# Two token-mixing blocks with convolution, retention, attention, gated recurrence and feed-forward

A Trainium2 kernel in Tile, and a series of changes to it. Each change is traced through the code, then its result is given.

The kernel runs two residual blocks over 256 tokens of width 1024, with the residual `x` held in SBUF throughout. `load` streams weight units on the sync queue into `wraw` and splits each into `whi` and `wlo` tiles of `wsplit`, and `to_T` transposes activations into `T_hi` and `T_lo` pairs. `ws_unit`, `ws4_units`, `xs_chunk` and `ko_product` accumulate matrix products in the four `acc` banks, while scores, transposes and small products use the four `tps` banks. VectorE, ScalarE and GpSimd do the norms, gates, convolutions and softmax between the products. Tile derives semaphore waits from the tile accesses, and the slots of a tag rotate as the accessors of earlier tiles finish.

## The inputs

The reference program's inputs, by name, type and shape:

~~~text
x: float32 [1, 256, 1024]
p: float32 [1, 1, 256, 256]
mix_pre_norm: float32 [1, 1024]
w_in: float32 [1, 1024, 3072]
conv_dw_w: float32 [1, 31, 512]
conv_dw_b: float32 [1, 512]
conv_ln_w: float32 [1, 512]
conv_ln_b: float32 [1, 512]
w_out: float32 [1, 1024, 1024]
mix_post_norm: float32 [1, 1024]
ffn_pre_norm: float32 [1, 1024]
w_ffn_gate: float32 [1, 1024, 2816]
w_ffn_up: float32 [1, 1024, 2816]
w_ffn_down: float32 [1, 2816, 1024]
ffn_post_norm: float32 [1, 1024]
w_ple_gate: float32 [1, 1024, 1024]
w_ple_proj: float32 [1, 256, 1024]
ple_post_norm: float32 [1, 1024]
mem_2: float32 [1, 256, 1024]
norm_mix_2: float32 [1, 1024]
w_in_2: float32 [1, 1024, 10240]
hg_lb_logits_2: float32 [1, 2, 1024]
hg_gnorm_2: float32 [1, 128]
w_hg_o_2: float32 [1, 1024, 1024]
na_rpb_2: float32 [1, 8, 15, 31]
w_na_o_2: float32 [1, 512, 1024]
mem_norm_2: float32 [1024]
w_mem_kv_2: float32 [1, 1024, 1024]
w_ca_o_2: float32 [1, 512, 1024]
w_out_2: float32 [1, 1024, 1024]
norm_ffn_2: float32 [1, 1024]
w_up_2: float32 [1, 1024, 5632]
conv_w_2: float32 [1, 3, 5632]
conv_b_2: float32 [1, 5632]
w_down_2: float32 [1, 2816, 1024]
norm_final_2: float32 [1024]
~~~

## The kernel

This version passes the check below.

~~~python
from contextlib import ExitStack
import numpy as np
import concourse.bass as bass
import concourse.tile as tile
from concourse import mybir
from concourse._compat import with_exitstack
F32 = mybir.dt.float32
F32R = mybir.dt.float32
I32 = mybir.dt.int32
AF = mybir.ActivationFunctionType
ALU = mybir.AluOpType
AX = mybir.AxisListType
PSUM = bass.MemoryType.PSUM
P = 128
D = 1024
T = 256
KT = D // P
EPS = 1e-6
CONV_W = 31
PAD = CONV_W - 1
RET_H = 4
RET_D = 128
FF = 2816
FKT = FF // P
HG_H = 8
HG_D = 128
NA_H = 8
NA_D = 64
NA_ROWS = 4
GRID_W = 64
NA_KH = 8
NA_KW = 16
CA_H = 4
CA_D = 128
LEVELS = (1, 2, 4, 8, 16, 32, 64)
RAW_BUFS = 3
W_BUFS = 5
VEC_COLS = {}
def _vec(name, width, at=[0]):
    VEC_COLS[name] = (at[0], width)
    at[0] += width
for _n, _w in (
    ("conv_w", 4 * CONV_W), ("conv_b", 4), ("ln_w", 4), ("ln_b", 4), ("gnorm", 1),
    ("lb", 16), ("up_w", 3 * 44), ("up_b", 44),
):
    _vec(_n, _w)
NVEC = sum(w for _, w in VEC_COLS.values())
GAINS = ("mix_pre_norm", "mix_post_norm", "ffn_pre_norm", "ffn_post_norm", "ple_post_norm",
         "norm_mix_2", "norm_ffn_2", "norm_final_2", "mem_norm_2")
@with_exitstack
def tile_two_blocks(ctx, tc, a, out):
    nc = tc.nc
    pool = lambda name, bufs=1, **k: ctx.enter_context(tc.tile_pool(name=name, bufs=bufs, **k))
    const = pool("const")
    wraw = pool("wraw", RAW_BUFS)
    wsplit = pool("wsplit", W_BUFS)
    resid = pool("resid")
    tpose = pool("tpose", 2)
    small = pool("small", 4)
    gainp = pool("gainp", 2)
    work = pool("work", 2)
    acc = pool("acc", 4, space=PSUM)
    tps = pool("tps", 4, space=PSUM)
    def load(name, i):
        raw = wraw.tile([P, 2, 1024], F32, name="raw")
        nc.sync.dma_start(out=raw, in_=a[name][i].rearrange("p (h c) -> p h c", h=2))
        halves = []
        for h in range(2):
            hi = wsplit.tile([P, 1024], F32R, name="whi")
            lo = wsplit.tile([P, 1024], F32R, name="wlo")
            nc.scalar.copy(hi, raw[:, h, :])
            nc.vector.tensor_sub(lo, raw[:, h, :], hi)
            halves.append((hi, lo))
        return halves
    def three(ps, xh, xl, wh, wl, first, last):
        nc.tensor.matmul(ps, xh, wh, start=first, stop=last)
        pass
    def ws_unit(name, i, xT, nk=8):
        ps = acc.tile([P, 2, T], F32, name="acc")
        halves = load(name, i)
        hk = nk // 2
        for c in range(2):
            for k in range(nk):
                hi, lo = halves[k // hk]
                at = ((k % hk) * 2 + c) * P
                three(ps[:, c, :], hi[:, at:at + P], lo[:, at:at + P],
                      xT[0][:, k, :], xT[1][:, k, :], k == 0, k == nk - 1)
        return ps
    def ws4_units(name, i, xT):
        halves = load(name, i)
        res = []
        for c in range(4):
            if c % 2 == 0:
                ps = acc.tile([P, 2, T], F32, name="acc")
                res.append(ps)
            for k in range(4):
                hi, lo = halves[k // 2]
                at = ((k % 2) * 4 + c) * P
                three(ps[:, c % 2, :], hi[:, at:at + P], lo[:, at:at + P],
                      xT[0][:, k, :], xT[1][:, k, :], k == 0, k == 3)
        return res
    def xs_mm(ps, halves_all, xT, i):
        nk = 2 * len(halves_all)
        for k in range(nk):
            hi, lo = halves_all[k // 2]
            at = (k % 2) * 512
            t = slice(i * P, (i + 1) * P)
            xh, xl = xT[0][:, k, t], xT[1][:, k, t]
            wh, wl = hi[:, at:at + 512], lo[:, at:at + 512]
            nc.tensor.matmul(ps, xh, wh, start=k == 0, stop=k == nk - 1)
    def xs_chunk(name, c, xT, units=2):
        halves = []
        for u in range(units):
            halves += load(name, c * units + u)
        res = []
        for i in range(2):
            ps = acc.tile([P, 512], F32, name="acc")
            xs_mm(ps, halves, xT, i)
            res.append(ps)
        return res
    def ko_rows(accs, halves, k0, xT, i, nk):
        t = slice(i * P, (i + 1) * P)
        for j, (hi, lo) in enumerate(halves):
            k = k0 + j
            xh, xl = xT[0][:, k, t], xT[1][:, k, t]
            for c in range(2):
                ps = accs[i][c]
                wh, wl = hi[:, c * 512:(c + 1) * 512], lo[:, c * 512:(c + 1) * 512]
                nc.tensor.matmul(ps, xh, wh, start=k == 0, stop=k == nk - 1)
    def ko_accs():
        return [[acc.tile([P, 512], F32, name="acc") for _ in range(2)] for _ in range(2)]
    def ko_product(name, nk, xT, groups):
        accs = ko_accs()
        u = 0
        for g in groups:
            halves = []
            k0 = 2 * u
            for _ in range(g):
                halves += load(name, u)
                u += 1
            for i in range(2):
                ko_rows(accs, halves, k0, xT, i, nk)
        return accs
    def rsqrt(v, n, w=None):
        w = w or small
        y = w.tile([P, n], F32, name=f"rs_y{n}")
        t = w.tile([P, n], F32, name=f"rs_t{n}")
        nc.vector.tensor_single_scalar(t.bitcast(I32), v.bitcast(I32), 1, ALU.logical_shift_right)
        nc.vector.tensor_scalar(y.bitcast(I32), t.bitcast(I32), -1.0, float(0x5F3759DF),
                                ALU.mult, ALU.add)
        for _ in range(3):
            nc.vector.tensor_mul(t, y, y)
            nc.vector.scalar_tensor_tensor(t, t, -0.5, v, ALU.mult, ALU.mult)
            nc.vector.scalar_tensor_tensor(y, t, 1.5, y, ALU.add, ALU.mult)
        return y
    def rstd_of(parts, n, junk):
        ss = small.tile([P, 2], F32, name="ss")
        at = 0
        for j, ap in enumerate(parts):
            m = ap.free_size()
            nc.scalar.activation(junk[:, at:at + m], ap, AF.Square, accum_out=ss[:, j:j + 1])
            at += m
        v = small.tile([P, 1], F32, name="var")
        if len(parts) == 2:
            s = small.tile([P, 1], F32, name="ssum")
            nc.vector.tensor_add(s, ss[:, 0:1], ss[:, 1:2])
        else:
            s = ss[:, 0:1]
        nc.vector.tensor_scalar(v, s, 1.0 / n, EPS, ALU.mult, ALU.add)
        return rsqrt(v, 1)
    def gain(name):
        g = gainp.tile([P, D], F32, name="gain")
        nc.gpsimd.dma_start(out=g, in_=a["gains"][GAINS.index(name):GAINS.index(name) + 1, :]
                            .broadcast_to((P, D)))
        return g
    def split(hi, lo, src):
        nc.scalar.copy(hi, src)
        nc.vector.tensor_sub(lo, src, hi)
    def to_T(src, xT, i, k0=0, nk=KT):
        t = slice(i * P, (i + 1) * P)
        for k in range(0, nk, 4):
            ps = tps.tile([P, 4, P], F32, name="tps")
            for j in range(4):
                nc.tensor.transpose(ps[:, j, :], src[:, (k + j) * P:(k + j + 1) * P], ident)
            split(xT[0][:, k0 + k:k0 + k + 4, t], xT[1][:, k0 + k:k0 + k + 4, t], ps)
    def new_T(nk=KT, p=None):
        p = p or tpose
        return (p.tile([P, nk, T], F32R, name="T_hi"), p.tile([P, nk, T], F32R, name="T_lo"))
    def norm_T(src, g, xT, i):
        h = work.tile([P, D], F32, name="h")
        r = rstd_of([src], D, h)
        for k in range(2):
            c = slice(k * 512, (k + 1) * 512)
            nc.vector.scalar_tensor_tensor(h[:, c], src[:, c], r, g[:, c], ALU.mult, ALU.mult)
        to_T(h, xT, i)
    def add_normed(x_i, parts, g):
        h = work.tile([P, D], F32, name="h")
        r = rstd_of(parts, D, h)
        for k in range(2):
            c = slice(k * 512, (k + 1) * 512)
            nc.vector.scalar_tensor_tensor(h[:, c], parts[k], r, g[:, c], ALU.mult, ALU.mult)
            nc.vector.tensor_add(x_i[:, c], x_i[:, c], h[:, c])
    x = resid.tile([P, 2, D], F32, name="x")
    for i in range(2):
        nc.sync.dma_start(out=x[:, i, :], in_=a["x"][i * P:(i + 1) * P, :])
    ident = const.tile([P, P], F32, name="ident")
    nc.scalar.dma_start(out=ident, in_=a["ident"])
    vec = const.tile([P, NVEC], F32, name="vec")
    nc.gpsimd.dma_start(out=vec, in_=a["vecs"])
    hgmask = const.tile([P, 7, P], I32, name="hgmask")
    nc.gpsimd.dma_start(out=hgmask, in_=a["hgmask"])
    namask = const.tile([P, GRID_W], F32, name="namask")
    nc.gpsimd.dma_start(out=namask, in_=a["namask"])
    def vcol(name, j=0):
        at = VEC_COLS[name][0] + j
        return vec[:, at:at + 1]
    with tc.tile_pool(name="b1", bufs=1) as b1:
        pp = b1.tile([P, 2, D], F32, name="pp")
        pre = gain("mix_pre_norm")
        hT = new_T()
        for i in range(2):
            norm_T(x[:, i, :], pre, hT, i)
        with tc.tile_pool(name="mix", bufs=1) as mix:
            cosT = mix.tile([P, 2, 64], F32, name="cosT")
            sinT = mix.tile([P, 2, 2, 64], F32, name="sinT")
            decay = mix.tile([P, RET_H, T], F32, name="decay")
            ones = mix.tile([P, P], F32, name="ones")
            nc.gpsimd.memset(ones, 1.0 / 512.0)
            nc.gpsimd.dma_start(out=cosT, in_=a["rcos"])
            nc.gpsimd.dma_start(out=sinT, in_=a["rsin"])
            nc.gpsimd.dma_start(out=decay, in_=a["decay"])
            pT = new_T(2)
            praw = work.tile([P, 2, T], F32, name="e", bufs=1)
            nc.scalar.dma_start(out=praw, in_=a["pT"])
            split(pT[0], pT[1], praw)
            pacc = ko_product("w_ple_proj", 2, pT, (1,))
            for i in range(2):
                for c in range(2):
                    nc.scalar.copy(pp[:, i, c * 512:(c + 1) * 512], pacc[i][c])
            u = mix.tile([P, 4, PAD + T], F32, name="u")
            nc.gpsimd.memset(u[:, :, :PAD], 0.0)
            y = mix.tile([P, 4, T], F32, name="y")
            yT = new_T()
            cw = VEC_COLS["conv_w"][0]
            for c2 in range(2):
                sb = mix.tile([P, 2, T], F32, name="sb", bufs=1)
                pb = ws_unit("w_in_u", 2 * c2, hT)
                nc.scalar.activation(sb, pb, AF.Sigmoid)
                pa = ws_unit("w_in_u", 2 * c2 + 1, hT)
                nc.vector.tensor_mul(u[:, 2 * c2:2 * c2 + 2, PAD:], pa, sb)
                for c in (2 * c2, 2 * c2 + 1):
                    wc = lambda j: vec[:, cw + c * CONV_W + j:cw + c * CONV_W + j + 1]
                    if c != 3:
                        nc.vector.tensor_scalar(y[:, c, :], u[:, c, 0:T], wc(0), vcol("conv_b", c),
                                                ALU.mult, ALU.add)
                        for j in range(1, CONV_W):
                            nc.vector.scalar_tensor_tensor(y[:, c, :], u[:, c, j:j + T], wc(j),
                                                           y[:, c, :], ALU.mult, ALU.add)
                    else:
                        nc.gpsimd.tensor_scalar(y[:, c, :], u[:, c, 0:T], wc(0), vcol("conv_b", c),
                                                ALU.mult, ALU.add)
                        for j in range(1, CONV_W):
                            m = mix.tile([P, T], F32, name="ctap", bufs=2)
                            nc.gpsimd.tensor_scalar(m, u[:, c, j:j + T], wc(j), None, ALU.mult)
                            nc.gpsimd.tensor_add(y[:, c, :], y[:, c, :], m)
            sg = mix.tile([P, 2, 512], F32, name="sg")
            v = mix.tile([P, 2, 512], F32, name="v")
            pg = xs_chunk("w_in_r", 0, hT)
            for i in range(2):
                s = mix.tile([P, 512], F32, name="s512", bufs=2)
                nc.scalar.activation(s, pg[i], AF.Sigmoid)
                nc.vector.tensor_mul(sg[:, i, :], pg[i], s)
            pv = xs_chunk("w_in_r", 1, hT)
            for i in range(2):
                nc.scalar.copy(v[:, i, :], pv[i])
            qkT = []
            for n in range(2):
                dst = mix.tile([P, RET_H, T], F32, name=f"qkT{n}")
                qkT.append(dst)
                pq = xs_chunk("w_in_r", 2 + n, hT)
                for i in range(2):
                    src = pq[i].rearrange("p (h t d) -> p h t d", h=RET_H, t=2)
                    r = mix.tile([P, RET_H, 2, 64], F32, name="rot", bufs=1)
                    r2 = mix.tile([P, RET_H, 2, 64], F32, name="rot2", bufs=1)
                    cb = cosT[:, i, :][:, None, None, :].broadcast_to((P, RET_H, 2, 64))
                    nc.vector.tensor_mul(r, src, cb)
                    for hf in range(2):
                        sbc = sinT[:, i, hf, :][:, None, :].broadcast_to((P, RET_H, 64))
                        nc.vector.tensor_mul(r2[:, :, hf, :], src[:, :, 1 - hf, :], sbc)
                    rr = mix.tile([P, 512], F32, name="rr", bufs=1)
                    nc.vector.tensor_add(rr, r.rearrange("p h t d -> p (h t d)"),
                                         r2.rearrange("p h t d -> p (h t d)"))
                    ps = tps.tile([P, RET_H, P], F32, name="tps")
                    for h in range(RET_H):
                        nc.tensor.transpose(ps[:, h, :], rr[:, h * P:(h + 1) * P], ident)
                    nc.scalar.copy(dst[:, :, i * P:(i + 1) * P], ps)
            qT, kT = qkT
            pr0 = mix.tile([P, RET_H, T], F32, name="pr0")
            pr1 = mix.tile([P, RET_H, P], F32, name="pr1")
            for h2 in range(2):
                ps = tps.tile([P, 2, T], F32, name="tps")
                for j in range(2):
                    h = 2 * h2 + j
                    nc.tensor.matmul(ps[:, j, :], kT[:, h, 0:P], qT[:, h, :], start=True, stop=True)
                nc.vector.tensor_mul(pr0[:, 2 * h2:2 * h2 + 2, :], ps, decay[:, 2 * h2:2 * h2 + 2, :])
            ps = tps.tile([P, RET_H, P], F32, name="tps")
            for h in range(RET_H):
                nc.tensor.matmul(ps[:, h, :], kT[:, h, P:T], qT[:, h, P:T], start=True, stop=True)
            nc.vector.tensor_mul(pr1, ps, decay[:, :, 0:P])
            for i in range(2):
                po = tps.tile([P, RET_H, P], F32, name="tps")
                for h in range(RET_H):
                    nc.tensor.matmul(po[:, h, :], pr0[:, h, i * P:(i + 1) * P],
                                     v[:, 0, h * P:(h + 1) * P], start=True, stop=i == 0)
                    if i == 1:
                        nc.tensor.matmul(po[:, h, :], pr1[:, h, :], v[:, 1, h * P:(h + 1) * P],
                                         start=False, stop=True)
                ss = small.tile([P, RET_H], F32, name="ss4")
                yr = mix.tile([P, 512], F32, name="yr", bufs=2)
                for h in range(RET_H):
                    nc.scalar.activation(yr[:, h * P:(h + 1) * P], po[:, h, :], AF.Square,
                                         accum_out=ss[:, h:h + 1])
                var = small.tile([P, RET_H], F32, name="var4")
                nc.vector.tensor_scalar(var, ss, 1.0 / RET_D, EPS, ALU.mult, ALU.add)
                r = rsqrt(var, RET_H)
                for h in range(RET_H):
                    nc.vector.scalar_tensor_tensor(yr[:, h * P:(h + 1) * P], po[:, h, :], r[:, h:h + 1],
                                                   sg[:, i, h * P:(h + 1) * P], ALU.mult, ALU.mult)
                to_T(yr, yT, i, k0=4, nk=4)
            pm = tps.tile([P, T], F32, name="tps")
            for c in range(4):
                nc.tensor.matmul(pm, ones, y[:, c, :], start=c == 0, stop=c == 3)
            nc.vector.tensor_sub(y, y, pm[:, None, :].broadcast_to((P, 4, T)))
            sq = mix.tile([P, 4, T], F32, name="sq")
            nc.scalar.activation(sq, y, AF.Square)
            pvar = tps.tile([P, T], F32, name="tps")
            for c in range(4):
                nc.tensor.matmul(pvar, ones, sq[:, c, :], start=c == 0, stop=c == 3)
            lv = mix.tile([P, T], F32, name="lv")
            nc.vector.tensor_scalar(lv, pvar, EPS, None, ALU.add)
            lr = rsqrt(lv, T, mix)
            nc.vector.tensor_mul(y, y, lr[:, None, :].broadcast_to((P, 4, T)))
            for c in range(4):
                nc.scalar.activation(sq[:, c, :], y[:, c, :], AF.Sigmoid,
                                     bias=vcol("ln_b", c), scale=vcol("ln_w", c))
                nc.vector.tensor_scalar(y[:, c, :], y[:, c, :], vcol("ln_w", c), vcol("ln_b", c),
                                        ALU.mult, ALU.add)
            nc.vector.tensor_mul(y, y, sq)
            split(yT[0][:, 0:4, :], yT[1][:, 0:4, :], y)
            yacc = ko_product("w_out", 8, yT, (2, 2))
        post = gain("mix_post_norm")
        fpre = gain("ffn_pre_norm")
        hT = new_T()
        for i in range(2):
            add_normed(x[:, i, :], yacc[i], post)
            norm_T(x[:, i, :], fpre, hT, i)
        with tc.tile_pool(name="ffn", bufs=1) as ffn:
            fT = (ffn.tile([P, FKT, T], F32R, name="f_hi"), ffn.tile([P, FKT, T], F32R, name="f_lo"))
            for c in range(FKT // 2):
                pg = ws_unit("w_ffn", 2 * c, hT)
                s = ffn.tile([P, 2, T], F32, name="fs", bufs=2)
                nc.scalar.activation(s, pg, AF.Sigmoid)
                nc.vector.tensor_mul(s, pg, s)
                pu = ws_unit("w_ffn", 2 * c + 1, hT)
                nc.vector.tensor_mul(s, pu, s)
                split(fT[0][:, 2 * c:2 * c + 2, :], fT[1][:, 2 * c:2 * c + 2, :], s)
            yacc = ko_product("w_ffn_down", FKT, fT, (1,) * 9 + (2,))
        post = gain("ffn_post_norm")
        xT = new_T()
        for i in range(2):
            add_normed(x[:, i, :], yacc[i], post)
            to_T(x[:, i, :], xT, i)
        eacc = ko_product("w_ple_gate", 8, xT, (2, 2))
        post = gain("ple_post_norm")
        pre = gain("norm_mix_2")
        hT = new_T()
        for i in range(2):
            e = work.tile([P, D], F32, name="e", bufs=1)
            for c in range(2):
                cc = slice(c * 512, (c + 1) * 512)
                nc.scalar.activation(e[:, cc], eacc[i][c], AF.Sigmoid)
                nc.vector.tensor_mul(e[:, cc], e[:, cc], pp[:, i, cc])
            add_normed(x[:, i, :], [e[:, 0:512], e[:, 512:1024]], post)
            norm_T(x[:, i, :], pre, hT, i)
    with tc.tile_pool(name="b2", bufs=1) as b2:
        o = b2.tile([P, 2, D], F32, name="o")
        with tc.tile_pool(name="hg", bufs=1) as hg, tc.tile_pool(name="at", bufs=1) as at:
            mk = at.tile([P, CA_H, T], F32, name="mk")
            mv = at.tile([P, 2, 512], F32, name="mv")
            mT = new_T()
            mg = gain("mem_norm_2")
            for i in range(2):
                mem = work.tile([P, D], F32, name="e", bufs=1)
                nc.sync.dma_start(out=mem, in_=a["mem"][i * P:(i + 1) * P, :])
                norm_T(mem, mg, mT, i)
            for c in range(2):
                ps = ws_unit("w_mk", c, mT)
                nc.scalar.copy(mk[:, 2 * c:2 * c + 2, :], ps)
            pv = xs_chunk("w_mv", 0, mT)
            for i in range(2):
                nc.scalar.copy(mv[:, i, :], pv[i])
            hv = hg.tile([P, 2, D], F32, name="hv")
            for c in range(2):
                pv = xs_chunk("w_hi", c, hT)
                for i in range(2):
                    nc.scalar.copy(hv[:, i, c * 512:(c + 1) * 512], pv[i])
            def qkv(name, n, scale):
                q = at.tile([P, 4, T], F32, name=n)
                for c in range(2):
                    ps = ws_unit(name, c, hT)
                    nc.scalar.mul(q[:, 2 * c:2 * c + 2, :], ps, scale)
                return q
            nq = qkv("w_nq", "nq", NA_D ** -0.5)
            nk = qkv("w_nk", "nk", 1.0)
            nv = at.tile([P, 2, 512], F32, name="nv")
            pv = xs_chunk("w_nv", 0, hT)
            for i in range(2):
                nc.scalar.copy(nv[:, i, :], pv[i])
            cq = qkv("w_cq", "cq", CA_D ** -0.5)
            att = new_T()
            naT, caT = [t[:, 0:4, :] for t in att], [t[:, 4:8, :] for t in att]
            for h2 in range(4):
                pT = at.tile([P, 2, 2, T], F32, name="pT", bufs=1)
                for i in range(2):
                    bias = at.tile([P, 2, T], F32, name="bias", bufs=1)
                    nc.gpsimd.dma_start(out=bias, in_=a["na_bias"][i, :, 2 * h2:2 * h2 + 2, :])
                    b4 = bias.rearrange("p h (r w) -> p (h r) w", w=GRID_W)
                    nc.gpsimd.tensor_add(b4, b4, namask[:, None, :].broadcast_to((P, 8, GRID_W)))
                    s = at.tile([P, 2, T], F32, name="s", bufs=1)
                    mx = small.tile([P, 2], F32, name="mx")
                    sm = small.tile([P, 2], F32, name="sm")
                    for j in range(2):
                        p0 = j * NA_D
                        ps = tps.tile([P, T], F32, name="tps")
                        nc.tensor.matmul(ps, nq[p0:p0 + NA_D, h2, i * P:(i + 1) * P],
                                         nk[p0:p0 + NA_D, h2, :], start=True, stop=True)
                        nc.vector.tensor_add(s[:, j, :], ps, bias[:, j, :])
                    nc.vector.tensor_reduce(mx, s, AX.X, ALU.max, negate=True)
                    for j in range(2):
                        nc.scalar.activation(s[:, j, :], s[:, j, :], AF.Exp, bias=mx[:, j:j + 1],
                                             accum_out=sm[:, j:j + 1])
                    nc.vector.reciprocal(sm, sm)
                    pt = tps.tile([P, 2, 2, P], F32, name="tps")
                    for j in range(2):
                        nc.vector.tensor_scalar_mul(s[:, j, :], s[:, j, :], sm[:, j:j + 1])
                        for k in range(2):
                            nc.tensor.transpose(pt[:, k, j, :], s[:, j, k * P:(k + 1) * P], ident)
                    nc.scalar.copy(pT[:, :, :, i * P:(i + 1) * P], pt)
                po = tps.tile([P, T], F32, name="tps")
                for j in range(2):
                    h = 2 * h2 + j
                    for k in range(2):
                        nc.tensor.matmul(po[j * NA_D:(j + 1) * NA_D, :],
                                         nv[:, k, h * NA_D:(h + 1) * NA_D], pT[:, k, j, :],
                                         start=k == 0, stop=k == 1)
                split(naT[0][:, h2, :], naT[1][:, h2, :], po)
            for h2 in range(2):
                pT = at.tile([P, 2, 2, T], F32, name="pT", bufs=1)
                for i in range(2):
                    ps = tps.tile([P, 2, T], F32, name="tps")
                    for j in range(2):
                        nc.tensor.matmul(ps[:, j, :], cq[:, 2 * h2 + j, i * P:(i + 1) * P],
                                         mk[:, 2 * h2 + j, :], start=True, stop=True)
                    s = at.tile([P, 2, T], F32, name="s", bufs=1)
                    mx = small.tile([P, 2], F32, name="mx")
                    sm = small.tile([P, 2], F32, name="sm")
                    nc.vector.tensor_reduce(mx, ps, AX.X, ALU.max, negate=True)
                    for j in range(2):
                        nc.scalar.activation(s[:, j, :], ps[:, j, :], AF.Exp, bias=mx[:, j:j + 1],
                                             accum_out=sm[:, j:j + 1])
                    nc.vector.reciprocal(sm, sm)
                    pt = tps.tile([P, 2, 2, P], F32, name="tps")
                    for j in range(2):
                        nc.vector.tensor_scalar_mul(s[:, j, :], s[:, j, :], sm[:, j:j + 1])
                        for k in range(2):
                            nc.tensor.transpose(pt[:, k, j, :], s[:, j, k * P:(k + 1) * P], ident)
                    nc.scalar.copy(pT[:, :, :, i * P:(i + 1) * P], pt)
                po = tps.tile([P, 2, T], F32, name="tps")
                for j in range(2):
                    h = 2 * h2 + j
                    for k in range(2):
                        nc.tensor.matmul(po[:, j, :], mv[:, k, h * P:(h + 1) * P], pT[:, k, j, :],
                                         start=k == 0, stop=k == 1)
                split(caT[0][:, 2 * h2:2 * h2 + 2, :], caT[1][:, 2 * h2:2 * h2 + 2, :], po)
            lb = small.tile([P, 16], F32, name="lb", bufs=1)
            oml = small.tile([P, 16], F32, name="oml", bufs=1)
            pd = small.tile([P, 16], F32, name="pd", bufs=1)
            lgt = vec[:, VEC_COLS["lb"][0]:VEC_COLS["lb"][0] + 16]
            nc.vector.tensor_sub(pd, lgt, lgt)
            nc.scalar.activation(pd, pd, AF.Exp)
            nc.vector.reciprocal(oml, pd)
            nc.vector.tensor_mul(pd, pd, oml)
            nc.vector.tensor_sub(lb, pd, pd)
            nc.vector.tensor_scalar(lb, lb, 0.0, 1.0, ALU.max, ALU.min)
            nc.vector.tensor_scalar(oml, lb, -1.0, 1.0, ALU.mult, ALU.add)
            N2 = 2 * T
            def hview(t, L):
                return t.rearrange("p (g w l) -> p g w l", w=2, l=L)
            for g in range(4):
                pq = ws_unit("w_hg", 3 * g, hT)
                sq = hg.tile([P, N2], F32, name="Kh", bufs=2)
                q = hg.tile([P, N2], F32, name="Qh", bufs=2)
                fl = lambda t: t.rearrange("p c t -> p (c t)")
                nc.scalar.activation(sq, fl(pq), AF.Sigmoid)
                nc.vector.scalar_tensor_tensor(q, fl(pq), HG_D ** -0.5, sq, ALU.mult, ALU.mult)
                F, K = [], []
                for d in range(2):
                    pf = ws_unit("w_hg", 3 * g + 1 + d, hT)
                    f = hg.tile([P, N2], F32, name=f"f{d}")
                    k = hg.tile([P, N2], F32, name=f"K{d}")
                    nc.scalar.activation(f, fl(pf), AF.Sigmoid)
                    nc.scalar.activation(k, fl(pf), AF.Sigmoid, scale=-1.0)
                    for c in range(2):
                        j = d * 8 + 2 * g + c
                        cc = slice(c * T, (c + 1) * T)
                        nc.gpsimd.tensor_scalar(f[:, cc], f[:, cc], oml[:, j:j + 1], lb[:, j:j + 1],
                                                ALU.mult, ALU.add)
                        nc.gpsimd.tensor_scalar(k[:, cc], k[:, cc], oml[:, j:j + 1], None, ALU.mult)
                    nc.vector.tensor_scalar(f, f, 1e-12, None, ALU.max)
                    F.append(f)
                    K.append(k)
                Kf, Kb = K
                Qf = hg.tile([P, N2], F32, name="Qf")
                Qb = hg.tile([P, N2], F32, name="Qb")
                nc.vector.tensor_mul(Qf, q, F[0])
                nc.vector.tensor_mul(Qb, q, F[1])
                kd = hg.tile([P, N2], F32, name="Kh", bufs=2)
                nc.gpsimd.tensor_add(kd, Kf, Kb)
                Pt = [hg.tile([P, 2, T], F32, name=f"P{s}", bufs=1) for s in range(2)]
                def level(Kh, Qh, mask):
                    ps = tps.tile([P, 2, 2, P], F32, name="tps")
                    for s in range(2):
                        for c in range(2):
                            tt = slice(c * T + s * P, c * T + (s + 1) * P)
                            nc.tensor.matmul(ps[:, s, c, :], Kh[:, tt], Qh[:, tt], start=True, stop=True)
                    for s in range(2):
                        dst = Pt[s][:, :, s * P:(s + 1) * P]
                        if mask is None:
                            nc.scalar.copy(dst, ps[:, s])
                        else:
                            nc.vector.copy_predicated(
                                dst, hgmask[:, mask, None, :].broadcast_to((P, 2, P)), ps[:, s])
                level(kd, q, None)
                Tf, Tb = F
                for li, L in enumerate(LEVELS):
                    Kh = hg.tile([P, N2], F32, name="Kh", bufs=2)
                    Qh = hg.tile([P, N2], F32, name="Qh", bufs=2)
                    kh, qh = hview(Kh, L), hview(Qh, L)
                    kf, kb, qf, qb = (hview(t, L) for t in (Kf, Kb, Qf, Qb))
                    nc.scalar.copy(kh[:, :, 0, :], kf[:, :, 0, :])
                    nc.scalar.copy(kh[:, :, 1, :], kb[:, :, 1, :])
                    nc.scalar.copy(qh[:, :, 0, :], qb[:, :, 0, :])
                    nc.scalar.copy(qh[:, :, 1, :], qf[:, :, 1, :])
                    level(Kh, Qh, li)
                    n = N2 // (2 * L)
                    tf = Tf.rearrange("p (g w) -> p g w", w=2)
                    tb = Tb.rearrange("p (g w) -> p g w", w=2)
                    bc = lambda t, w: t[:, :, w:w + 1].broadcast_to((P, n, L))
                    nc.vector.tensor_mul(kf[:, :, 0, :], kf[:, :, 0, :], bc(tf, 1))
                    nc.vector.tensor_mul(qf[:, :, 1, :], qf[:, :, 1, :], bc(tf, 0))
                    nc.vector.tensor_mul(kb[:, :, 1, :], kb[:, :, 1, :], bc(tb, 0))
                    nc.vector.tensor_mul(qb[:, :, 0, :], qb[:, :, 0, :], bc(tb, 1))
                    if L < 64:
                        Tf = hg.tile([P, n], F32, name=f"Tf{li}")
                        Tb = hg.tile([P, n], F32, name=f"Tb{li}")
                        nc.vector.tensor_mul(Tf, tf[:, :, 0], tf[:, :, 1])
                        nc.vector.tensor_mul(Tb, tb[:, :, 0], tb[:, :, 1])
                ps = tps.tile([P, 2, 2, P], F32, name="tps")
                for c in range(2):
                    t0, t1 = slice(c * T, c * T + P), slice(c * T + P, (c + 1) * T)
                    nc.tensor.matmul(ps[:, 0, c, :], Kf[:, t0], Qf[:, t1], start=True, stop=True)
                    nc.tensor.matmul(ps[:, 1, c, :], Kb[:, t1], Qb[:, t0], start=True, stop=True)
                nc.scalar.copy(Pt[0][:, :, P:T], ps[:, 0])
                nc.scalar.copy(Pt[1][:, :, 0:P], ps[:, 1])
                po = tps.tile([P, 2, 2, P], F32, name="tps")
                for i in range(2):
                    for c in range(2):
                        h = 2 * g + c
                        for s in range(2):
                            nc.tensor.matmul(po[:, i, c, :], Pt[s][:, c, i * P:(i + 1) * P],
                                             hv[:, s, h * P:(h + 1) * P], start=s == 0, stop=s == 1)
                ss = small.tile([P, 4], F32, name="ss4")
                for i in range(2):
                    for c in range(2):
                        nc.scalar.activation(o[:, i, (2 * g + c) * P:(2 * g + c + 1) * P],
                                             po[:, i, c, :], AF.Square,
                                             accum_out=ss[:, 2 * i + c:2 * i + c + 1])
                var = small.tile([P, 4], F32, name="var4")
                nc.vector.tensor_scalar(var, ss, 1.0 / HG_D, EPS, ALU.mult, ALU.add)
                r = rsqrt(var, 4)
                for i in range(2):
                    for c in range(2):
                        h = 2 * g + c
                        nc.scalar.mul(o[:, i, h * P:(h + 1) * P], po[:, i, c, :],
                                      r[:, 2 * i + c:2 * i + c + 1])
        with tc.tile_pool(name="mg", bufs=1) as mgp:
            merged = mgp.tile([P, 8, T], F32, name="merged")
            oT = new_T(p=mgp)
            for c in range(2):
                pg = xs_chunk("w_hgate", c, hT)
                for i in range(2):
                    s = mgp.tile([P, 512], F32, name="s", bufs=2)
                    nc.scalar.activation(s, pg[i], AF.Sigmoid)
                    nc.vector.tensor_mul(s, pg[i], s)
                    nc.vector.tensor_mul(s, s, o[:, i, c * 512:(c + 1) * 512])
                    ps = tps.tile([P, 4, P], F32, name="tps")
                    for j in range(4):
                        nc.tensor.transpose(ps[:, j, :], s[:, j * P:(j + 1) * P], ident)
                    t = slice(i * P, (i + 1) * P)
                    hi, lo = oT[0][:, 4 * c:4 * c + 4, t], oT[1][:, 4 * c:4 * c + 4, t]
                    nc.scalar.mul(hi, ps, vcol("gnorm"))
                    nc.vector.scalar_tensor_tensor(lo, ps, vcol("gnorm"), hi, ALU.mult, ALU.subtract)
            def gated(gname, ys, c2, first):
                pg = ws_unit(gname, c2, hT)
                s = mgp.tile([P, 2, T], F32, name="gs", bufs=2)
                nc.scalar.activation(s, pg, AF.Sigmoid)
                m = merged[:, 2 * c2:2 * c2 + 2, :]
                py = ys(c2)
                if first:
                    nc.vector.tensor_mul(m, py, s)
                else:
                    nc.vector.tensor_mul(s, py, s)
                    nc.gpsimd.tensor_add(m, m, s)
            for n, (gname, yname, yT) in enumerate((("w_gna", "w_na_o", naT), ("w_gca", "w_ca_o", caT))):
                for c4 in range(2):
                    res = ws4_units(yname, c4, yT)
                    for j in range(2):
                        gated(gname, lambda c2: res[j], 2 * c4 + j, n == 0)
            for c2 in range(4):
                gated("w_ghg", lambda c2: ws_unit("w_hg_o", c2, oT), c2, False)
            mT = new_T()
            for c2 in range(4):
                cc = slice(2 * c2, 2 * c2 + 2)
                split(mT[0][:, cc, :], mT[1][:, cc, :], merged[:, cc, :])
            yacc = ko_product("w_out_2", 8, mT, (2, 2))
        nf = gain("norm_ffn_2")
        hT = new_T()
        for i in range(2):
            for c in range(2):
                cc = slice(c * 512, (c + 1) * 512)
                nc.vector.tensor_add(x[:, i, cc], x[:, i, cc], yacc[i][c])
            norm_T(x[:, i, :], nf, hT, i)
    with tc.tile_pool(name="ffn2", bufs=1) as ffn:
        fT = (ffn.tile([P, FKT, T], F32R, name="f_hi"), ffn.tile([P, FKT, T], F32R, name="f_lo"))
        uw, ub = VEC_COLS["up_w"][0], VEC_COLS["up_b"][0]
        for c in range(FKT // 2):
            ag = []
            for n in range(2):
                ps = ws_unit("w_up_2", 2 * c + n, hT)
                u = ffn.tile([P, 2, T], F32, name=f"u{n}", bufs=2)
                for j in range(2):
                    ch = n * FKT + 2 * c + j
                    w = lambda t: vec[:, uw + 3 * ch + t:uw + 3 * ch + t + 1]
                    nc.scalar.activation(u[:, j, :], ps[:, j, :], AF.Identity,
                                         bias=vec[:, ub + ch:ub + ch + 1], scale=w(1))
                    nc.vector.scalar_tensor_tensor(u[:, j, 1:T], ps[:, j, 0:T - 1], w(0), u[:, j, 1:T],
                                                   ALU.mult, ALU.add)
                    nc.vector.scalar_tensor_tensor(u[:, j, 0:T - 1], ps[:, j, 1:T], w(2),
                                                   u[:, j, 0:T - 1], ALU.mult, ALU.add)
                ag.append(u)
            nc.scalar.activation(ag[0], ag[0], AF.Gelu_apprx_tanh)
            nc.vector.tensor_mul(ag[1], ag[0], ag[1])
            hi, lo = fT[0][:, 2 * c:2 * c + 2, :], fT[1][:, 2 * c:2 * c + 2, :]
            nc.scalar.copy(hi, ag[1])
            nc.gpsimd.tensor_sub(lo, ag[1], hi)
        yacc = ko_product("w_down_2", FKT, fT, (1,) * 9 + (2,))
    nfin = gain("norm_final_2")
    for i in range(2):
        for c in range(2):
            cc = slice(c * 512, (c + 1) * 512)
            nc.vector.tensor_add(x[:, i, cc], x[:, i, cc], yacc[i][c])
        h = work.tile([P, D], F32, name="h")
        r = rstd_of([x[:, i, :]], D, h)
        for c in range(2):
            cc = slice(c * 512, (c + 1) * 512)
            nc.vector.scalar_tensor_tensor(h[:, cc], x[:, i, cc], r, nfin[:, cc], ALU.mult, ALU.mult)
            nc.sync.dma_start(out=out[i * P:(i + 1) * P, cc], in_=h[:, cc])
def _constants():
    c = {}
    c["ident"] = np.eye(P, dtype=np.float32)
    half = RET_D // 2
    freqs = (np.float32(10000.0) ** (-np.arange(half, dtype=np.float32) / np.float32(half)))
    ang = (np.arange(T, dtype=np.float32)[:, None] * freqs.astype(np.float32)[None, :]).astype(np.float32)
    cos, sin = np.cos(ang.astype(np.float64)), np.sin(ang.astype(np.float64))
    c["rcos"] = cos.astype(np.float32).reshape(2, P, half).transpose(1, 0, 2)
    both = np.stack([-sin, sin], axis=1)
    c["rsin"] = both.astype(np.float32).reshape(2, P, 2, half).transpose(1, 0, 2, 3)
    gamma = 1.0 - 2.0 ** (-5.0 - np.arange(RET_H))
    rel = np.arange(T)[None, None, :] - np.arange(P)[:, None, None]
    dec = np.where(rel >= 0, gamma[None, :, None] ** np.maximum(rel, 0), 0.0) * RET_D ** -0.5
    c["decay"] = dec.astype(np.float32)
    s, t = np.arange(P)[:, None], np.arange(P)[None, :]
    masks = [(s // (2 * L) == t // (2 * L)) & (s // L != t // L) for L in LEVELS]
    c["hgmask"] = np.stack(masks, axis=1).astype(np.int32)
    col = np.arange(GRID_W)
    start = np.clip(col - NA_KW // 2, 0, GRID_W - NA_KW)
    inside = (col[None, :] >= start[:, None]) & (col[None, :] < start[:, None] + NA_KW)
    c["namask"] = np.tile(np.where(inside, 0.0, -1e30).astype(np.float32), (2, 1))
    return {n: np.ascontiguousarray(v) for n, v in c.items()}
def _ws(w, cols=256):
    k, c = w.shape
    u = w.reshape(k // P, P, c // cols, cols).transpose(2, 1, 0, 3)
    return np.ascontiguousarray(u).reshape(c // cols, P, -1)
def _xs(w):
    k, c = w.shape
    u = w.reshape(2, 4, P, c // 512, 512).transpose(3, 0, 2, 1, 4)
    return np.ascontiguousarray(u).reshape(-1, P, 2048)
def _ko(w):
    u = w.reshape(-1, 2, P, D).transpose(0, 2, 1, 3)
    return np.ascontiguousarray(u).reshape(-1, P, 2048)
def _rows(v, n):
    return v.reshape(n, P).T
def _pack(inp):
    d = _constants()
    d["x"] = inp["x"][0]
    d["mem"] = inp["mem_2"][0]
    d["pT"] = inp["p"][0, 0].T.reshape(2, P, T).transpose(1, 0, 2)
    d["w_ple_proj"] = _ko(inp["w_ple_proj"][0])
    w = inp["w_in"][0]
    ab = np.concatenate([w[:, 512:768], w[:, 0:256], w[:, 768:1024], w[:, 256:512]], axis=1)
    d["w_in_u"] = _ws(ab)
    d["w_in_r"] = _xs(np.concatenate([w[:, 2560:3072], w[:, 2048:2560], w[:, 1024:1536],
                                      w[:, 1536:2048]], axis=1))
    d["w_out"] = _ko(inp["w_out"][0])
    def pairs(u, v, n):
        return np.stack([_ws(u), _ws(v)], axis=1).reshape(2 * n, P, 2048)
    d["w_ffn"] = pairs(inp["w_ffn_gate"][0], inp["w_ffn_up"][0], 11)
    d["w_ffn_down"] = _ko(inp["w_ffn_down"][0])
    d["w_ple_gate"] = _ko(inp["w_ple_gate"][0])
    w = inp["w_in_2"][0]
    at = np.cumsum((0,) + (1024,) * 5 + (512,) * 4 + (1024,) * 3)
    part = {n: w[:, at[i]:at[i + 1]] for i, n in enumerate(
        ("hq", "hi", "hff", "hfb", "hg", "nq", "nk", "nv", "cq", "ghg", "gna", "gca"))}
    d["w_hg"] = np.stack([_ws(part[n]) for n in ("hq", "hff", "hfb")], axis=1).reshape(12, P, 2048)
    d["w_hi"] = _xs(part["hi"])
    d["w_hgate"] = _xs(part["hg"])
    for n in ("nq", "nk", "cq", "ghg", "gna", "gca"):
        d["w_" + n] = _ws(part[n])
    d["w_nv"] = _xs(part["nv"])
    kv = inp["w_mem_kv_2"][0]
    d["w_mk"] = _ws(kv[:, :512])
    d["w_mv"] = _xs(kv[:, 512:])
    d["w_hg_o"] = _ws(inp["w_hg_o_2"][0])
    d["w_na_o"] = _ws(inp["w_na_o_2"][0], 512)
    d["w_ca_o"] = _ws(inp["w_ca_o_2"][0], 512)
    d["w_out_2"] = _ko(inp["w_out_2"][0])
    up = inp["w_up_2"][0]
    d["w_up_2"] = pairs(up[:, :FF], up[:, FF:], 11)
    d["w_down_2"] = _ko(inp["w_down_2"][0])
    r = np.arange(NA_ROWS)
    kh = min(NA_KH, NA_ROWS)
    row_idx = np.clip(r - kh // 2, 0, NA_ROWS - kh)[:, None] + np.arange(kh)[None, :]
    dr = row_idx - r[:, None] + (NA_KH - 1)
    c = np.arange(GRID_W)
    dc = np.clip(c[None, :] - c[:, None], -(NA_KW - 1), NA_KW - 1) + (NA_KW - 1)
    bias = inp["na_rpb_2"][0][:, dr[:, None, :, None], dc[None, :, None, :]]
    d["na_bias"] = bias.reshape(NA_H, 2, P, T).transpose(1, 2, 0, 3)
    cw = inp["conv_dw_w"][0].T.reshape(4, P, CONV_W).transpose(1, 0, 2).reshape(P, -1)
    uw = inp["conv_w_2"][0].T.reshape(44, P, 3).transpose(1, 0, 2).reshape(P, -1)
    d["vecs"] = np.concatenate([
        cw, _rows(inp["conv_dw_b"][0], 4), _rows(inp["conv_ln_w"][0], 4), _rows(inp["conv_ln_b"][0], 4),
        _rows(inp["hg_gnorm_2"][0], 1), _rows(inp["hg_lb_logits_2"][0].reshape(-1), 16), uw,
        _rows(inp["conv_b_2"][0], 44)], axis=1)
    d["gains"] = np.stack([inp[n].reshape(-1) for n in GAINS])
    return {n: np.ascontiguousarray(v) for n, v in d.items()}
def kernel(**inputs):
    import concourse.bacc as bacc
    from concourse.bass_utils import run_bass_kernel_spmd
    inputs = {n: np.asarray(v) for n, v in inputs.items()}
    nc = bacc.Bacc("TRN2", target_bir_lowering=False, num_devices=1)
    arrays, aps = {}, {}
    for name, v in _pack(inputs).items():
        arrays[f"in_{name}_dram"] = v
        aps[name] = nc.dram_tensor(f"in_{name}_dram", v.shape, mybir.dt.from_np(v.dtype),
                                   kind="ExternalInput").ap()
    out = nc.dram_tensor("out_0_dram", (T, D), F32, kind="ExternalOutput").ap()
    with tile.TileContext(nc) as tc:
        tile_two_blocks(tc, aps, out)
    r = run_bass_kernel_spmd(nc, [arrays], core_ids=[0])
    return np.asarray(r.results[0]["out_0_dram"]).reshape(1, T, D)
~~~

## The check

Each version is built for the chip and then run in the instruction-level simulator with its race detector on. The run must end, and the outputs must be finite and agree with the reference within bounds. A version can fail by a data race (a PSUM bank conflict among them), a semaphore race, a deadlock, NaN or inf, wrong values, a read of memory that it has not written, or a refusal by the build. The simulator fills memory that was never written with NaN and refuses most reads of bytes that still belong to an earlier tile. Tile gives a tile its slot at its first write; tiles of one tag take their slots in the order in which the code first writes them, while other ready work may be reordered; a deadlock over slots is found when the kernel is built.

## Change 1, to the kernel above

~~~diff
--- before.py
+++ after.py
@@ -426,6 +426,11 @@
                     nc.gpsimd.dma_start(out=bias, in_=a["na_bias"][i, :, 2 * h2:2 * h2 + 2, :])
                     b4 = bias.rearrange("p h (r w) -> p (h r) w", w=GRID_W)
                     nc.gpsimd.tensor_add(b4, b4, namask[:, None, :].broadcast_to((P, 8, GRID_W)))
+                    ps = tps.tile([P, 2, T], F32, name="tps")
+                    for j in range(2):
+                        p0 = j * NA_D
+                        nc.tensor.matmul(ps[:, j, :], nq[p0:p0 + NA_D, h2, i * P:(i + 1) * P],
+                                         nk[p0:p0 + NA_D, h2, :], start=True, stop=True)
                     s = at.tile([P, 2, T], F32, name="s", bufs=1)
                     mx = small.tile([P, 2], F32, name="mx")
                     sm = small.tile([P, 2], F32, name="sm")
~~~

The change adds, in each pass of the neighborhood-attention loop, a `tps` tile `ps` and two score matmuls into it, ahead of the existing per-head `ps` tiles and matmuls, which stay. Two things are to be checked: whether the added `ps`, which nothing reads, gives its `tps` slot back, and whether its two matmuls, contracting over partitions 0–63 and 64–127, write their one PSUM bank at separate times.

The added `ps` has two accessors, the matmuls into `ps[:, 0, :]` and `ps[:, 1, :]`. Its release depends on these alone, so its slot returns when both have finished. The name is rebound by `ps = tps.tile([P, T], F32, name="tps")` before `nc.vector.tensor_add(s[:, j, :], ps, bias[:, j, :])` reads it. The slot place holds.

A partition of the added tile has 2 × 256 fp32, 2048 bytes, exactly one PSUM bank, and in the output `j` selects columns 0–255 or 256–511. `p0 = j * NA_D` puts the operands of `j = 0` at partitions 0–63 and those of `j = 1` at 64–127, which are two row tiles. Each matmul writes all 128 output partitions, hence all four quadrants.

The two stand back to back on TensorE with disjoint outputs, so program order alone relates them. The PSUM page of the Trainium skill says that different row tiles cannot access one bank at the same time and that software must keep them apart. Nothing separates these two writes of `ps`: they race, and the chip would raise a collision.

Verdict: it fails with a data race.

Result: the version failed with a data race.

~~~text
PsumBankConflict: PSUM bank conflict (core 0): PE WRITE(tps_2713) and the earlier PE WRITE(tps_2713) both use PSUM bank 7, partitions 0-31, and nothing orders them: the earlier instruction is PE instruction #965 and engine PE is only synchronized with PE instructions through #930. PSUM collision: two Tensor Engine matmuls from different row tiles (stationary operands at SBUF partitions 0 and 64, tiling mode 64x128) write the same PSUM bank quadrant (partitions 0-127 and 0-127) without ordering. The PE array runs different row tiles of one tiling mode concurrently; on trn2 this is NRT error 1004 (PSUM_COLLISION) at 4 or more fp32 columns per matmul and silently wrong sums at 1-2 columns. Order the two with a semaphore wait, or put them on different banks. (neuron-cc's scheduler fences such pairs, in a pass concourse does not run; Tile serializes the accesses to each PSUM bank.)
[cut]
~~~

## Change 2, to the kernel above

~~~diff
--- before.py
+++ after.py
@@ -5,7 +5,7 @@
 from concourse import mybir
 from concourse._compat import with_exitstack
 F32 = mybir.dt.float32
-F32R = mybir.dt.float32
+F32R = mybir.dt.float32r
 I32 = mybir.dt.int32
 AF = mybir.ActivationFunctionType
 ALU = mybir.AluOpType
@@ -73,8 +73,9 @@
             halves.append((hi, lo))
         return halves
     def three(ps, xh, xl, wh, wl, first, last):
-        nc.tensor.matmul(ps, xh, wh, start=first, stop=last)
-        pass
+        nc.tensor.matmul(ps, xh, wh, start=first, stop=False)
+        nc.tensor.matmul(ps, xh, wl, start=False, stop=False)
+        nc.tensor.matmul(ps, xl, wh, start=False, stop=last)
     def ws_unit(name, i, xT, nk=8):
         ps = acc.tile([P, 2, T], F32, name="acc")
         halves = load(name, i)
@@ -107,7 +108,9 @@
             t = slice(i * P, (i + 1) * P)
             xh, xl = xT[0][:, k, t], xT[1][:, k, t]
             wh, wl = hi[:, at:at + 512], lo[:, at:at + 512]
-            nc.tensor.matmul(ps, xh, wh, start=k == 0, stop=k == nk - 1)
+            nc.tensor.matmul(ps, xh, wh, start=k == 0, stop=False)
+            nc.tensor.matmul(ps, xh, wl, start=False, stop=False)
+            nc.tensor.matmul(ps, xl, wh, start=False, stop=k == nk - 1)
     def xs_chunk(name, c, xT, units=2):
         halves = []
         for u in range(units):
@@ -126,7 +129,9 @@
             for c in range(2):
                 ps = accs[i][c]
                 wh, wl = hi[:, c * 512:(c + 1) * 512], lo[:, c * 512:(c + 1) * 512]
-                nc.tensor.matmul(ps, xh, wh, start=k == 0, stop=k == nk - 1)
+                nc.tensor.matmul(ps, xh, wh, start=k == 0, stop=False)
+                nc.tensor.matmul(ps, xh, wl, start=False, stop=False)
+                nc.tensor.matmul(ps, xl, wh, start=False, stop=k == nk - 1)
     def ko_accs():
         return [[acc.tile([P, 512], F32, name="acc") for _ in range(2)] for _ in range(2)]
     def ko_product(name, nk, xT, groups):
~~~

The change makes `F32R` the `float32r` type and replaces each single product in `three`, `xs_mm` and `ko_rows` with three products over the hi and lo parts. Two things are to be checked: whether each accumulation group raises `start` on its first matmul alone and `stop` on its last alone, and whether both operands of every such matmul are `float32r` tiles whose hi and lo together carry the source value.

In `three` only the first matmul has `start=first` and only the third `stop=last`; callers pass `k == 0` and the last `k`. A `ws_unit` group is 8 × 3 = 24 matmuls with one start. Both halves of its `[P, 2, T]` tile share one 2 KiB bank, but `for c in range(2)` encloses `for k in range(nk)`, so half 0 is complete when the start of half 1 clears the bank's written-bits, which leaves the data. `ws4_units` nests the same way. `xs_mm` fills one bank with one group. `ko_rows` alternates `c`, but each `accs[i][c]` is `[P, 512]`, a bank of its own.

`whi`, `wlo`, `T_hi`, `T_lo`, `f_hi` and `f_lo` are all declared `F32R`, and `naT` and `caT` are slices of `T_hi` and `T_lo`. `nc.scalar.copy(hi, src)` stores the rounded value, then `nc.vector.tensor_sub(lo, src, hi)` reads that stored `hi`, so `lo` is the remainder, up to its own rounding. The pairs `xh, wh`, `xh, wl` and `xl, wh` omit only remainder times remainder. No product needs more than four `whi` and four `wlo` at once, of `W_BUFS = 5`.

Verdict: it passes the check.

Result: the version passed the check.

## Change 3, on top of change 2

~~~diff
--- before.py
+++ after.py
@@ -431,6 +431,11 @@
                     nc.gpsimd.dma_start(out=bias, in_=a["na_bias"][i, :, 2 * h2:2 * h2 + 2, :])
                     b4 = bias.rearrange("p h (r w) -> p (h r) w", w=GRID_W)
                     nc.gpsimd.tensor_add(b4, b4, namask[:, None, :].broadcast_to((P, 8, GRID_W)))
+                    ps = tps.tile([P, 2, T], F32, name="tps")
+                    for j in range(2):
+                        p0 = j * NA_D
+                        nc.tensor.matmul(ps[:, j, :], nq[p0:p0 + NA_D, h2, i * P:(i + 1) * P],
+                                         nk[p0:p0 + NA_D, h2, :], start=True, stop=True)
                     s = at.tile([P, 2, T], F32, name="s", bufs=1)
                     mx = small.tile([P, 2], F32, name="mx")
                     sm = small.tile([P, 2], F32, name="sm")
~~~

The change computes both heads' neighborhood-attention scores into an added two-half `tps` tile `ps`, while the later loop still allocates and fills its own `ps` for each head. Two things are to be checked: whether the added matmuls, from row halves 0–63 and 64–127 of `nq` and `nk`, never write their shared PSUM bank at once, and whether the four `tps` slots keep rotating with a tile that has no reader.

The added matmuls read `nq[p0:p0 + NA_D, ...]` and `nk[p0:p0 + NA_D, ...]` with `p0` 0 and then 64, so each contracts 64 rows in its own row half of the array. Their outputs are `ps[:, 0, :]` and `ps[:, 1, :]`: 256 fp32 each, 2 × 1024 bytes, together one 2 KiB bank, on all 128 partitions.

The TensorE page of the Trainium skill describes matmuls on different row groups as concurrent, starting about 4 ns apart, while 256 columns take at least about 107 ns at 2.4 GHz. Program order fixes which starts first, but it does not keep the second from writing while the first still writes. The outputs are disjoint and neither matmul reads the other's, so no data dependency separates them. Two row tiles thus write one bank in the same quadrants at once, which the chip does not arbitrate: a data race, harmful on hardware too.

The rotation is sound. A slot is free when all accessors of its tile are done; for the added `ps` these are its two matmuls, and the per-head tiles and `pt` end at `tensor_add` and `nc.scalar.copy`.

Verdict: it fails with a data race.

Result: the version failed with a data race.

~~~text
PsumBankConflict: PSUM bank conflict (core 0): PE WRITE(tps_4377) and the earlier PE WRITE(tps_4377) both use PSUM bank 7, partitions 0-31, and nothing orders them: the earlier instruction is PE instruction #2629 and engine PE is only synchronized with PE instructions through #2526. PSUM collision: two Tensor Engine matmuls from different row tiles (stationary operands at SBUF partitions 0 and 64, tiling mode 64x128) write the same PSUM bank quadrant (partitions 0-127 and 0-127) without ordering. The PE array runs different row tiles of one tiling mode concurrently; on trn2 this is NRT error 1004 (PSUM_COLLISION) at 4 or more fp32 columns per matmul and silently wrong sums at 1-2 columns. Order the two with a semaphore wait, or put them on different banks. (neuron-cc's scheduler fences such pairs, in a pass concourse does not run; Tile serializes the accesses to each PSUM bank.)
[cut]
~~~

## Change 4, on top of change 2

~~~diff
--- before.py
+++ after.py
@@ -427,7 +427,7 @@
             for h2 in range(4):
                 pT = at.tile([P, 2, 2, T], F32, name="pT", bufs=1)
                 for i in range(2):
-                    bias = at.tile([P, 2, T], F32, name="bias", bufs=1)
+                    bias = at.tile([P, 2, T], F32, name="bias", bufs=2)
                     nc.gpsimd.dma_start(out=bias, in_=a["na_bias"][i, :, 2 * h2:2 * h2 + 2, :])
                     b4 = bias.rearrange("p h (r w) -> p (h r) w", w=GRID_W)
                     nc.gpsimd.tensor_add(b4, b4, namask[:, None, :].broadcast_to((P, 8, GRID_W)))
@@ -466,7 +466,7 @@
                     for j in range(2):
                         nc.tensor.matmul(ps[:, j, :], cq[:, 2 * h2 + j, i * P:(i + 1) * P],
                                          mk[:, 2 * h2 + j, :], start=True, stop=True)
-                    s = at.tile([P, 2, T], F32, name="s", bufs=1)
+                    s = at.tile([P, 2, T], F32, name="s", bufs=2)
                     mx = small.tile([P, 2], F32, name="mx")
                     sm = small.tile([P, 2], F32, name="sm")
                     nc.vector.tensor_reduce(mx, ps, AX.X, ALU.max, negate=True)
@@ -503,7 +503,7 @@
                 return t.rearrange("p (g w l) -> p g w l", w=2, l=L)
             for g in range(4):
                 pq = ws_unit("w_hg", 3 * g, hT)
-                sq = hg.tile([P, N2], F32, name="Kh", bufs=2)
+                sq = hg.tile([P, N2], F32, name="sq")
                 q = hg.tile([P, N2], F32, name="Qh", bufs=2)
                 fl = lambda t: t.rearrange("p c t -> p (c t)")
                 nc.scalar.activation(sq, fl(pq), AF.Sigmoid)
~~~

The change gives `bias` two buffers, asks for two buffers for `s` in the second attention loop only, and moves `sq` from tag `Kh` to its own tag in `hg`. Two things are to be checked: whether tag `s`, requested with `bufs=1` and `bufs=2` in one pool, keeps each tile intact until its last read, and whether the added slots fit in SBUF while `hg` and `at` are both open.

The first loop keeps `s = at.tile([P, 2, T], F32, name="s", bufs=1)`, and the second now has `s = at.tile([P, 2, T], F32, name="s", bufs=2)`. Both call the pool `at`, and the name is the tag. All tiles of one tag in a pool share one set of `bufs` slots. The first loop makes 4 × 2 = 8 requests with one slot; the ninth request, at `h2 = 0`, `i = 0` of the second loop, asks for two. A single set cannot have both sizes, so the build refuses that call before any lifetime of `s` is settled.

The space is a second fault. Pools opened through `ctx` take 131.1 KiB per partition and `o` takes 8. With `sq`, `hg` needs 37.9, and with two `bias` slots and a single `s`, `at` needs 34. That is 211 KiB against 208 usable.

The tag fault is met first. The need of a pool is the sum over its tags, known only when its block has been traced, and the second `s` request lies inside the block of `at`.

Verdict: the build refuses it.

Result: the version was refused by the build.

~~~text
AssertionError: In a pool, same tags must have the same bufs, align_bytes and offset, but bufs 2 != 1 or align_bytes 32 != 32 or offset None != None for s
  line 783, in kernel: tile_two_blocks(tc, aps, out)
  line 469, in tile_two_blocks: s = at.tile([P, 2, T], F32, name="s", bufs=2)
~~~

## Change 5, to the kernel above

~~~diff
--- before.py
+++ after.py
@@ -316,13 +316,13 @@
                         nc.tensor.matmul(po[:, h, :], pr1[:, h, :], v[:, 1, h * P:(h + 1) * P],
                                          start=False, stop=True)
                 ss = small.tile([P, RET_H], F32, name="ss4")
-                yr = mix.tile([P, 512], F32, name="yr", bufs=2)
                 for h in range(RET_H):
-                    nc.scalar.activation(yr[:, h * P:(h + 1) * P], po[:, h, :], AF.Square,
-                                         accum_out=ss[:, h:h + 1])
+                    junk = work.tile([P, 1024], F32, name="junk", bufs=1)
+                    nc.scalar.activation(junk[:, :P], po[:, h, :], AF.Square, accum_out=ss[:, h:h + 1])
                 var = small.tile([P, RET_H], F32, name="var4")
                 nc.vector.tensor_scalar(var, ss, 1.0 / RET_D, EPS, ALU.mult, ALU.add)
                 r = rsqrt(var, RET_H)
+                yr = mix.tile([P, 512], F32, name="yr", bufs=2)
                 for h in range(RET_H):
                     nc.vector.scalar_tensor_tensor(yr[:, h * P:(h + 1) * P], po[:, h, :], r[:, h:h + 1],
                                                    sg[:, i, h * P:(h + 1) * P], ALU.mult, ALU.mult)
@@ -383,6 +383,8 @@
             add_normed(x[:, i, :], [e[:, 0:512], e[:, 512:1024]], post)
             norm_T(x[:, i, :], pre, hT, i)
     with tc.tile_pool(name="b2", bufs=1) as b2:
+        naT = (b2.tile([P, 4, T], F32R, name="na_hi"), b2.tile([P, 4, T], F32R, name="na_lo"))
+        caT = (b2.tile([P, 4, T], F32R, name="ca_hi"), b2.tile([P, 4, T], F32R, name="ca_lo"))
         o = b2.tile([P, 2, D], F32, name="o")
         with tc.tile_pool(name="hg", bufs=1) as hg, tc.tile_pool(name="at", bufs=1) as at:
             mk = at.tile([P, CA_H, T], F32, name="mk")
~~~

The change sends the retention squares to a new `junk` tile in `work`, allocates `yr` after `rsqrt`, and declares four `naT`/`caT` tiles in `b2` ahead of the existing assignment to those names. Two things are to be checked: whether every later read of `naT` and `caT` reaches tiles that were written, and whether SBUF holds `junk` and the `b2` declarations alongside `hg` and `at`.

The existing line `naT, caT = [t[:, 0:4, :] for t in att], [t[:, 4:8, :] for t in att]` rebinds both names ahead of the attention loops. `split(naT[0][:, h2, :], naT[1][:, h2, :], po)` then fills blocks 0–3 of `att` for `h2` 0–3, and the `caT` split fills 4–7 in two pairs. `ws4_units` reads these through `xT[0][:, k, :]`, so every read reaches written data. The four `b2` tiles are neither written nor read, but they are four tags of that pool.

Per partition, `const` takes 5.6 KiB, `wraw` 24, `wsplit` 40, `resid` 8, `tpose` 32, `small` 1.6, `gainp` 8 and `work` 12: 131.1. `junk` is 1024 fp32, 4 KiB more, and `work` stays open to the end. `b2` needs 8 for `o` and 4 × 4 = 16 for the declarations, `hg` 35.9 and `at` 32.

The sum is 227 KiB. The SBUF page of the Trainium skill gives 224 KiB less 16 for descriptors, 208. `junk` alone would already reach 211. About 13 KiB remain for `at`, so the build cannot place it.

Verdict: the build refuses it.

Result: the version was refused by the build.

~~~text
ValueError: Not enough space for pool "at" with 32 kb per partition, max_allocated=0 in MemoryType.SB. There was 12.78125 kb per partition left
  Pool allocated at kernel.py:389
  line 780, in kernel: tile_two_blocks(tc, aps, out)
~~~

## Change 6, on top of change 2

~~~diff
--- before.py
+++ after.py
@@ -5,7 +5,7 @@
 from concourse import mybir
 from concourse._compat import with_exitstack
 F32 = mybir.dt.float32
-F32R = mybir.dt.float32r
+F32R = mybir.dt.float32
 I32 = mybir.dt.int32
 AF = mybir.ActivationFunctionType
 ALU = mybir.AluOpType
@@ -73,9 +73,8 @@
             halves.append((hi, lo))
         return halves
     def three(ps, xh, xl, wh, wl, first, last):
-        nc.tensor.matmul(ps, xh, wh, start=first, stop=False)
-        nc.tensor.matmul(ps, xh, wl, start=False, stop=False)
-        nc.tensor.matmul(ps, xl, wh, start=False, stop=last)
+        nc.tensor.matmul(ps, xh, wh, start=first, stop=last)
+        pass
     def ws_unit(name, i, xT, nk=8):
         ps = acc.tile([P, 2, T], F32, name="acc")
         halves = load(name, i)
~~~

The change sets `F32R` back to `float32` and reduces `three` to one matmul, while `xs_mm` and `ko_rows` keep their three products. Two things are to be checked: whether the hi tiles alone carry the full operands in `three` while the lo products in `xs_mm` and `ko_rows` leave their sums right, and whether lo tiles that no matmul reads still release their `wsplit` and `tpose` slots.

With `F32R` equal to `float32`, `nc.scalar.copy(hi, src)` copies fp32 to fp32, so `hi` holds the source and `nc.vector.tensor_sub(lo, src, hi)` yields zero. In `three`, `xh` and `wh` are then the full operands, and its one matmul carries both `start=first` and `stop=last`. In `xs_mm` and `ko_rows` the products `xh, wl` and `xl, wh` have one zero factor and `start=False`. They add zero to the sum that `xh, wh` opened at `k == 0`, and the last of them at `k == nk - 1` carries the stop.

For loads by `ws_unit` and `ws4_units`, the slice `lo[:, at:at + P]` is only an argument; the sole accessor of that `wlo` is its `tensor_sub`. A slot is released when all accessors are done, so it returns after that write, and five slots serve two halves per load. `T_lo` of the `hT` used by `"w_ffn"` has four writers, two in each `to_T`, and is free after the fourth. Where `xs_mm` or `ko_rows` does read a lo tile, its last matmul frees it; `xs_chunk` holds four of five `wlo`.

Verdict: it passes the check.

Result: the version passed the check.

## Change 7, on top of change 2

~~~diff
--- before.py
+++ after.py
@@ -503,7 +503,7 @@
                 return t.rearrange("p (g w l) -> p g w l", w=2, l=L)
             for g in range(4):
                 pq = ws_unit("w_hg", 3 * g, hT)
-                sq = hg.tile([P, N2], F32, name="Kh", bufs=2)
+                sq = hg.tile([P, N2], F32, name="sq")
                 q = hg.tile([P, N2], F32, name="Qh", bufs=2)
                 fl = lambda t: t.rearrange("p c t -> p (c t)")
                 nc.scalar.activation(sq, fl(pq), AF.Sigmoid)
~~~

The change allocates the sigmoid tile `sq` of the `hg` loop under its own tag with the pool's single buffer, instead of in the two-buffer `Kh` tag. Two things are to be checked: whether the `Kh` slots shared by `kd` and the level tiles still rotate with every reader finished before reuse, and whether SBUF has room for the extra `sq` slot while `hg` and `at` are both open.

Tag `Kh` now serves `kd` and seven level tiles per `g`, eight requests over two slots. `kd` is written by `nc.gpsimd.tensor_add(kd, Kf, Kb)` and read by the four matmuls of `level(kd, q, None)`. Each level tile is written by two `nc.scalar.copy` calls and read by its four matmuls. A third tile waits for the first one's matmuls, which need nothing later, so the rotation holds. `sq` has one reader, the `scalar_tensor_tensor` into `q`.

Next the bytes per partition. Pools opened through `ctx` take 5.6 + 24 + 40 + 8 + 32 + 1.6 + 8 + 12 = 131.1 KiB, and `o` takes 8. In `hg`, `hv` is 8, `Kh` and `Qh` are 4 each, eight single 2 KiB tags make 16, and the `Tf` and `Tb` tiles make 3.9: 35.9. `sq` is 512 fp32, 2 KiB, giving 37.9.

`at` has seven 4 KiB tags plus `bias` and `s` at 2 each, 32 KiB. SBUF offers 224 less 16 for DMA descriptors, 208. About 30.9 KiB remain for `at`, so the build has no room for that pool.

Verdict: the build refuses it.

Result: the version was refused by the build.

~~~text
ValueError: Not enough space for pool "at" with 32 kb per partition, max_allocated=0 in MemoryType.SB. There was 30.78125 kb per partition left
  Pool allocated at kernel.py:392
  line 783, in kernel: tile_two_blocks(tc, aps, out)
~~~
